# A change to a kernel

A Trainium2 kernel in raw Bass. Each change is traced through the code before it is run; then its result is given, and at the end why.

## The inputs

From the reference program:

~~~python
D_MODEL = 1024
BATCH = 1
SEQ = 512
DEPTH = 1
ATTN_WIDTH = D_MODEL // 2
ATTN_HEAD_DIM = 64
ATTN_QK_DIM = ATTN_HEAD_DIM // 2
ATTN_HEADS = ATTN_WIDTH // ATTN_HEAD_DIM
POOL_WIDTH = D_MODEL // 4
POOL_WINDOWS = (2, 4, 8, 16)
POOL_GROUPS = len(POOL_WINDOWS)
POOL_GROUP_DIM = POOL_WIDTH // POOL_GROUPS
CONV_WIDTH = D_MODEL // 4
CONV_GROUPS = 4
CONV_K = 3
MIX_WIDTH = ATTN_WIDTH + POOL_WIDTH + CONV_WIDTH
IN_WIDTH = 3 * ATTN_WIDTH + POOL_WIDTH + 3 * CONV_WIDTH
D_FF = ((8 * D_MODEL // 3 + 255) // 256) * 256
Q_BLOCK = 128
EPS = 1e-6
HEAD_DIM = 64
NA_HEADS = 8
NB_HEADS = 8
NB_KV_HEADS = 2
GRID_W = 64
NA_KH_MAX = 8
NA_KW = 16
WIN = 128
BLOCK = 128
ROPE_THETA = 10000.0
D_FF_2 = 2816
WIDTH_A = NA_HEADS * HEAD_DIM
WIDTH_BQ = NB_HEADS * HEAD_DIM
WIDTH_BKV = NB_KV_HEADS * HEAD_DIM
D_IN = 3 * WIDTH_A + WIDTH_BQ + 2 * WIDTH_BKV + 2 * D_MODEL
_drawn_inputs = setup_inputs
def setup_inputs(seed=0):
    out = dict(first_inputs(seed))
    for name, value in second_inputs(seed + 1).items():
        if name != "x":
            out[name + "_2"] = value
    return out
def setup_inputs(seed=0):
    import zlib
    import numpy as np
    out = dict(_drawn_inputs(seed))
    spreads = {}
    factors = {'lambda_q1': 8.0,
     'lambda_k1': 8.0,
     'lambda_q2': 5.505,
     'lambda_k2': 8.0,
     'ffn1_norm_2': 6.576,
     'mix_norm_2': 8.0,
     'na_rpb_2': 8.0,
     'sink_logit_2': 8.0,
     'ffn2_norm_2': 19.583,
     'final_norm_2': 7.539}
    for name, (base, spread) in spreads.items():
        noise = np.random.default_rng([zlib.crc32(name.encode()), seed]).standard_normal(out[name].shape)
        drawn = base * np.exp(spread * noise) if base else spread * noise
        out[name] = __import__('jax').numpy.asarray(drawn.astype(out[name].dtype))
    for name, factor in factors.items():
        out[name] = (out[name] * factor).astype(out[name].dtype)
    return out
~~~

## The kernel

This version passes the check below. Parts that the changes do not touch are left out, as marked.

~~~python
from contextlib import ExitStack, contextmanager
import concourse.bass as bass
import numpy as np
from concourse import mybir
P = 128
T = 512
D = 1024
KD = D // P
TT = T // P
FF = 2816
KF = FF // P
HALF = KF // 2
H = 8
DQ1 = 32
DH = 64
GRID = 64
NEAR_ROWS, NEAR_COLS = 8, 16
DR = 2 * NEAR_ROWS - 1
DC = 2 * NEAR_COLS - 1
WIN = 128
EPS = 1e-6
# ... lines 22 to 37 left out
SH1, SC1, GT1, SH2, SC2, GT2 = (KD * j for j in range(6))
N_MOD = 6 * KD
# ... lines 40 to 72 left out
def repeat(eng, times, slopes):
    before = [(c, c.n, s) for c, s in slopes]
    with eng.Fori(0, times) as i:
        for c, _, s in before:
            c.i, c.slope = i, s
        yield i
    for c, n, s in before:
        assert c.n - n == s, (c.n - n, s)
        c.n, c.i = n + s * times, None
def program(nc, ins, out):
    ctx = ExitStack()
    with ctx:
        def sem(name):
            return ctx.enter_context(nc.semaphore(name))
        BASE = 16512
        END = nc.sbuf_usable_end
        area = {"at": BASE}
        def place(name, shape, dt=F32, at=None):
            size = int(np.prod(shape[1:])) * BYTES
            size += -size % 32
            where = area["at"] if at is None else at
            if at is None:
                area["at"] += size
                assert area["at"] <= END, (name, area["at"], END)
            return nc.alloc_sbuf_tensor_at(name, list(shape), dt, offset=where)
        def region(start, limit, items):
            at, got = start, []
            for name, shape, dt in items:
                size = int(np.prod(shape[1:])) * BYTES
                got.append(place(name, shape, dt, at))
                at += size + (-size % 32)
# ... lines 104 to 111 stand in the diff
        w_lo = place("w_lo", [P, 2, HALF * P], F32R)
        ident = place("ident", [P, P])
        turn_m = place("turn_m", [P, P])
        rows = place("rows", [P, P])
        vcol = place("vcol", [P, P])
        modc = place("modc", [P, N_MOD])
        scale1 = place("scale1", [P, KD])
        scale2 = place("scale2", [P, KD])
        gff = place("gff", [P, KD])
        cact = place("cact", [P, KD])
        small = place("small", [P, 32])
# ... lines 123 to 128 left out
        acc = place("acc", [P, 2, T])
        sq = place("sq", [P, 2, 2, T])
        rs = place("rs", [P, T])
        rs_half = place("rs_half", [P, T])
        rs_fin = place("rs_fin", [P, T])
        OVER = area["at"]
        BIG_SIZE = 2 * KF * T * BYTES
        BIG = END - BIG_SIZE
        BIG -= BIG % 32
# ... lines 138 to 153 stand in the diff
            ("v1_lo", [P, TT, T], F32R), ("wt_hi", [P, 2, TT, 2 * P], F32R),
            ("wt_lo", [P, 2, TT, 2 * P], F32R), ("o1", [P, 4, T], F32), ("p1", [P, 3, 2, T], F32),
            ("alibi", [P, 2, 2 * T - P], F32), ("dist", [P, 2 * T - P], F32)])
        y_side = place("y_side", [P, 4, T], F32, at1)
        assert at1 + 4 * T * BYTES <= BIG_END
        (pool_u, pool_s, pool_d, conv_c, conv_u, wpool_bd), _ = region(OVER, BIG, [
            ("pool_u", [P, T + 16], F32), ("pool_s", [P, 2, T + 16], F32), ("pool_d", [P, T], F32),
            ("conv_c", [P, 2, T], F32), ("conv_u", [P, 2, T + 2], F32), ("wpool_bd", [P, 2, P], F32)])
# ... lines 162 to 168 left out
        (qa, ka, va_hi, va_lo, qb, vb_hi, vb_lo, near, wt2_hi, wt2_lo, za, p2), _ = region(BIG2, END, [
            ("qa", [P, 4, T], F32), ("ka", [P, 4, T], F32), ("va_hi", [P, TT, T], F32R),
            ("va_lo", [P, TT, T], F32R), ("qb", [P, 4, T], F32), ("vb_hi", [P, TT, P], F32R),
            ("vb_lo", [P, TT, P], F32R), ("near", [P, 2, DR - 1, GRID], F32),
            ("wt2_hi", [P, 2, TT, 2 * P], F32R), ("wt2_lo", [P, 2, TT, 2 * P], F32R),
            ("za", [P, KD, T], F32), ("p2", [P, 3, T], F32)])
# ... lines 175 to 181 left out
        (t_sa, t_sb, t_m), _ = region(WT_AT + 2 * size4 + KD * T * BYTES, END, [
            (n, [P, T], F32) for n in ("t_sa", "t_sb", "t_m")])
        o_tok = place("o_tok", [P, TT, D], at=BIG)
        psum = ctx.enter_context(nc.psum_tensor("psum", [P, 8, T], F32))
        n_rpb = ins["rpb"].shape[0]
        rpb_rows = nc.dram_tensor("rpb_rows", (GRID, n_rpb), F32, kind="Internal").ap()
        S_V, S_Q0, S_MIX1 = 0, 4, 6
        S_OUT1 = 20
        S_GU = [28, 88, 198]
        S_DN = [72, 132, 242]
# ... lines 192 to 198 stand in the diff
            return HALF if any(a <= s < a + 2 * KD for a in S_DN) else KD
        def pieces_of(s):
# ... lines 201 to 207 stand in the diff
        rows_landed, x_landed, const_landed = sem("rows_landed"), sem("x_landed"), sem("const_landed")
        lam_landed, dist_landed, table_landed = sem("lam_landed"), sem("dist_landed"), sem("table_landed")
        rpb_copied = sem("rpb_copied")
# ... lines 211 to 217 stand in the diff
        lam_exp, lam_prod = sem("lam_exp"), sem("lam_prod")
        cact_set, x_rms, xn_set, mod_set, x_root = sem("cact_set"), sem("x_rms"), sem("xn_set"), sem("mod_set"), sem("x_root")
        h_high, h_ready = sem("h_high"), sem("h_ready")
        v_high = sem("v_high")
        alibi_set, expd, combined, wt_high = sem("alibi_set"), sem("expd"), sem("combined"), sem("wt_high")
        pads_set, pooled, conv_ready, conved, wpool_set = sem("pads_set"), sem("pooled"), sem("conv_ready"), sem("conved"), sem("wpool_set")
        side_set, o_squared, sub_scaled, y_set = sem("side_set"), sem("o_squared"), sem("sub_scaled"), sem("y_set")
        squared, summed, acc_clear = sem("squared"), sem("summed"), sem("acc_clear")
        cols_set, scale_set, root2 = sem("cols_set"), sem("scale_set"), sem("root2")
        scaled_x = sem("scaled_x")
        gate_scaled, gate_act, hid_set, hid_high, hid_ready = (sem(n) for n in (
            "gate_scaled", "gate_act", "hid_set", "hid_high", "hid_ready"))
        x_new = sem("x_new")
        roped, y2_high = sem("roped"), sem("y2_high")
# ... lines 232 to 240 left out
        bank, before, full, free_at = {}, {}, {}, {}
        last_turn, n_full, n_free = {}, [0] * 8, [0] * 8
        def plan(name, b, complete=None, read=None):
            if complete is None:
                n_full[b] += 1
                complete = (filled[b], n_full[b])
            if read is None:
                n_free[b] += 1
                read = (emptied[b], n_free[b])
            bank[name], before[name], full[name], free_at[name] = b, last_turn.get(b), complete, read
            last_turn[b] = name
        def plan_slab(name, b, s, read=None):
            plan(name, b, (w_used, s + 1), read)
        plan("vectors", 7)
        for k in range(KD):
# ... lines 256 to 264 stand in the diff
        plan_slab(("slab", S_Q0 + 1), 6, S_Q0 + 1)
        for u in range(UN1):
            for m in range(2):
# ... lines 268 to 279 stand in the diff
            plan(("sum", name), 6)
            if two:
                plan(("scale", name), 7)
                plan(("scale2", name), 6, read=(scale_set, nth))
            else:
                plan(("scale", name), 7, read=(scale_set, nth))
        def plan_ffn(f):
            for n in range(KF):
# ... lines 288 to 293 stand in the diff
        for n in range(KD):
            plan_slab(("out1", n), 4 + n % 2, S_OUT1 + n, (x_new, NEW_X["out1"] + n + 1))
        plan_scale("ffn0", 1)
# ... lines 297 to 327 left out
        def along(value, n, i=None, step=1):
# ... lines 329 to 332 left out
        N_CONSTS = 7
# ... lines 334 to 344 left out
        def wait_filled(eng, name, n=None, i=None, step=1):
            key = name if n is None else (*name, n)
            s_, v = full[key]
            if i is not None:
                v = along(lambda m: full[(*name, m)][1], n, i, step)
            eng.wait_ge(s_, v)
            return bank[key]
        def wait_emptied(eng, name):
            eng.wait_ge(*free_at[name])
        block = ctx.enter_context(nc.Block())
        @block.tensor
        def _(pe):
            def bank_of(name):
                return bank[name]
            def take(name, n=None, i=None, step=1):
                key = name if n is None else (*name, n)
                if i is not None:
                    key = (*name, n)
                    assert before[key] == (*name, n - step)
                    pe.wait_ge(free_at[key][0], along(lambda m: free_at[(*name, m)][1], n - step, i, step))
                elif before[key] is not None:
                    pe.wait_ge(*free_at[before[key]])
                return bank[key]
# ... lines 368 to 386 left out
            pe.transpose(psum[:, 7, 0:N_ROWS], rows[0:N_ROWS, :], ident[0:N_ROWS, 0:N_ROWS]).then_inc(filled[7], 1)
            pe.wait_ge(x_landed, 16 * TT)
            for src, name in ((x_tok, "x"), (xn_tok, "xn")):
                for k in range(KD):
                    if name == "xn" and k == 0:
                        pe.wait_ge(xn_set, TT)
                    b = take((name, k))
                    for i in range(TT):
# ... lines 395 to 421 stand in the diff
                    b = take(("v1", i)) if s == S_V else i
                    for j in range(2):
                        k = 2 * (s - S_V) + j
# ... lines 425 to 429 left out
                last.then_inc(w_used, 1)
            def whole(name, s, xs=hs, ready=None):
# ... lines 432 to 434 left out
                last.then_inc(w_used, 1)
# ... lines 436 to 446 left out
            for t in range(UN1 + 4):
# ... lines 448 to 461 left out
                if 0 <= u < UN1:
# ... lines 463 to 466 left out
                    last.then_inc(filled[b], 1)
                if t >= 5 and t % 2:
# ... lines 469 to 475 left out
                    b = take(("o1", g))
                    for kt in range(TT):
# ... lines 478 to 483 stand in the diff
                    for c2, src in enumerate((pool_d, pool_t)):
                        b = take(("pool", c2))
                        pe.matmul(psum[:, b, :], wpool_bd[:, c2, :], src[:, :], start=True, stop=True)\
                          .then_inc(filled[b], 1)
            b = take("sub_sum")
            pe.wait_ge(consts_set, N_CONSTS)
            for c in range(4):
                pe.wait_ge(o_squared, c + 1)
                for i in range(TT):
# ... lines 493 to 498 stand in the diff
                for i in range(TT):
                    for j in range(2):
                        at = 8 * i + 2 * c + j
                        last = pe.matmul(psum[DH * j:DH * j + DH, b, P * i:P * i + P],
                                         rsub[:, at:at + 1].to_broadcast([P, DH]), ident[:, :], start=True, stop=True)
                last.then_inc(filled[b], 1)
            ys = YS
            def out_proj(key, s0, xs, js, ready):
                def two(n0, i=None):
                    for n in (n0, n0 + 1):
                        await_slab(s0 + n, i, 2)
                        b = take((key,), n, i, 2)
                        chunk(psum[:, b, :], s0 + n, js, xs, ready).then_inc(w_used, 1)
# ... lines 512 to 532 left out
            def ffn(f, between):
                s0 = S_GU[f]
                h0 = 8 * GEN[f"ffn{f}"]
                def pair(n, i=None):
                    for key, sl in (("gate", 0), ("up", 1)):
                        await_slab(s0 + 2 * n + sl, i, 2)
                        b = take((key, f), n, i)
                        chunk(psum[:, b, :], s0 + sl, range(KD), hs, (h_ready, h0)).then_inc(w_used, 1)
                        if n == 0 and sl == 0:
                            between()
                def down_pair(n0, i=None):
                    for n in (n0, n0 + 1):
                        for half in range(2):
                            s = S_DN[f] + 2 * n + half
                            await_slab(s, i, 4)
                            b = take(("down", f), n, i, 2) if half == 0 else bank_of(("down", f, n))
                            ks = range(HALF * half, HALF * half + HALF)
                            chunk(psum[:, b, :], s, range(HALF), [(hid_hi[:, k, :], hid_lo[:, k, :]) for k in ks],
                                  (hid_ready, KF * f + HALF * half), half == 0, half == 1).then_inc(w_used, 1)
                pair(0)
# ... lines 553 to 558 stand in the diff
            ffn(0, lambda: None)
            def scale_ffn1():
                token_sums("ffn1", "down0", 2)
                spread(("scale", "ffn1"), 8, 2)
                spread(("scale2", "ffn1"), 4, 3)
# ... lines 564 to 670 left out
            for i in range(TT):
                for half in range(2):
# ... lines 673 to 677 left out
                    last.then_inc(filled[b], 1)
        @block.sync
        def _(sp):
# ... lines 681 to 699 stand in the diff
            def load(s, src, j0=0, j1=KD, n=P):
                sp.dma_start(raw(s, j0, j1, n), src).then_inc(raw_landed[s % 2], 16)
            w1 = ins["w_in"][0].rearrange("(k p) n -> p k n", p=P)
# ... lines 703 to 711 left out
            def columns(s0, w):
                src = w.rearrange("(k p) n -> p k n", p=P)
# ... lines 714 to 717 left out
            def ffn(f, w_gate, w_up, w_down):
                gate, up = (w.rearrange("(k p) n -> p k n", p=P) for w in (w_gate, w_up))
                with repeat(sp, KF, []) as i:
                    for n, src in enumerate((gate, up)):
                        free(S_GU[f] + n, i, 2)
                        load(S_GU[f] + n, src[:, :, bass.ds(i * P, P)])
                down = w_down.rearrange("(k p) n -> p k n", p=P)
                with repeat(sp, KD, []) as i:
                    for n in range(2):
                        free(S_DN[f] + n, i, 2)
                        load(S_DN[f] + n, down[:, HALF * n:HALF * n + HALF, bass.ds(i * P, P)], 0, HALF)
# ... lines 729 to 763 left out
            for i in range(TT):
                for side in tok_set:
                    sp.wait_ge(side, i + 1)
                sp.dma_start(out[0, P * i:P * i + P, :], o_tok[:, i, :]).then_inc(out_landed, 16)
            sp.wait_ge(out_landed, 16 * TT)
        @block.scalar
        def _(act):
            act.dma_start(ident[:, :], ins["k_ident"]).then_inc(const_landed, 16)
            act.dma_start(turn_m[:, :], ins["k_turn"]).then_inc(const_landed, 16)
            for name, n in VECTORS:
                r = ROW_OF[name]
                act.dma_start(rows[r:r + n, :], ins[name]).then_inc(rows_landed, 16)
            for n, name in enumerate(("lambda_q1", "lambda_q2", "lambda_k1", "lambda_k2")):
                act.dma_start(lamrow[:, DQ1 * n:DQ1 * n + DQ1], ins[name].to_broadcast([P, DQ1]))\
                   .then_inc(lam_landed, 16)
            act.dma_start(sink, ins["sink_logit_2"].to_broadcast([P, H])).then_inc(lam_landed, 16)
            act.dma_start(dist[:, :], ins["k_dist"]).then_inc(dist_landed, 16)
            for c in range(2):
                act.dma_start(count_sb[c], ins["k_count"][:, c, :]).then_inc(count_landed, 16)
            def split_high(s, i=None, step=1):
                act.wait_ge(raw_landed[s % 2], along(lambda m: landed_at[m], s, i, step))
                if s >= 2:
                    act.wait_ge(w_used, s - 1 if i is None else i * step + s - 1)
                n = tiles_of(s) * P
                act.activation(w_hi[:, s % 2, 0:n], w_raw[:, s % 2, 0:n], ACT.Identity).then_inc(w_high, 1)
            wait_emptied(act, "vectors")
            c0 = ROW_OF["c"]
            act.activation(cact[:, :], vcol[:, c0:c0 + KD], ACT.Silu).then_inc(cact_set, 1)
            act.wait_ge(x_landed, 16 * TT)
            for i in range(TT):
                if i:
                    act.wait_ge(x_rms, i)
                act.activation(junk[:, :], x_tok[:, i, :], ACT.Square, accum_out=rcol[:, i:i + 1]).then_inc(x_rms, 1)
            act.wait_ge(x_rms, TT)
            act.wait_ge(consts_set, N_CONSTS)
            act.activation(rcol[:, 4:8], rcol[:, 0:4], ACT.Sqrt, bias=eps, scale=1.0 / D).then_inc(x_root, 1)
            act.wait_ge(lam_prod, 1)
            act.activation(lamrow[:, 194:196], lamrow[:, 192:194], ACT.Exp).then_inc(lam_exp, 1)
# ... lines 802 to 813 stand in the diff
                               scale=scale1[:, k:k + 1]).then_inc(h_high, 1)
                if k == 0:
                    split_high(0)
            def alibi_table(h):
# ... lines 818 to 820 left out
                else:
                    act.wait_ge(dist_landed, 16)
# ... lines 823 to 917 left out
            def out_chunks(phase, s0, col=None):
                with repeat(act, KD // 2, []) as i:
                    for n in range(2):
# ... lines 921 to 923 left out
                        if col is not None:
                            next_h(n, i, 2, col_of(col, n, i, 2))
                        square(n, i)
            out_chunks("out1", S_OUT1)
            def root(name):
# ... lines 929 to 934 stand in the diff
                               scale=scale2[:, k:k + 1]).then_inc(h_high, 1)
            def ffn(f, between, down, last=False):
                s0 = S_GU[f]
                def pair(n, i=None):
                    split_high(s0 + 2 * n + 1, i, 2)
                    if n == 0:
                        between()
                    if f == 0:
                        b = wait_filled(act, ("gate", f), n, i)
                        act.activation(t_silu[:, :], psum[:, b, :], ACT.Silu).then_inc(gate_act, 1)
                    else:
                        v = KF * (f - 1) + n + 1
                        act.wait_ge(gate_scaled, v if i is None else i + v)
                        act.activation(t_silu[:, :], t_gate[:, :], ACT.Silu).then_inc(gate_act, 1)
                    split_high(s0 + 2 * n + 2, i, 2)
                    v = KF * f + n + 1
                    act.wait_ge(hid_set, v if i is None else i + v)
                    act.activation(hid_hi[:, slot_of(n, i), :], t_hid[:, :], ACT.Identity).then_inc(hid_high, 1)
                pair(0)
                with repeat(act, KF - 2, []) as i:
                    pair(1, i)
                pair(KF - 1)
                def down_pair(n0, i=None):
                    for n in (n0, n0 + 1):
                        s = S_DN[f] + 2 * n
                        wait_summed(f"down{f}", n, i, 2 if f == 0 else 1)
                        split_high(s + 1, i, 4)
                        if not (last and n == KD - 1):
                            split_high(s + 2, i, 4)
                        down(n, i)
                with repeat(act, KD // 2 - 1, []) as i:
                    down_pair(0, i)
                down_pair(KD - 2)
            def down0(n, i):
# ... lines 969 to 999 left out
            for t in range(UN2 + 5):
# ... lines 1001 to 1019 left out
                if t < UN2:
                    windowed, _, _, _, head, kts = unit2(t)
# ... lines 1022 to 1050 left out
        def _(dve):
            steps = Count()
            def done(ins_):
# ... lines 1054 to 1060 stand in the diff
            dve.tensor_copy(vcol[:, 0:N_ROWS], psum[:, b, 0:N_ROWS]).then_inc(emptied[b], 1)
            dve.wait_ge(lam_landed, 80)
            done(dve.tensor_tensor(lamrow[:, 128:192], lamrow[:, 0:64], lamrow[:, 64:128], ALU.mult))
            dve.tensor_reduce(lamrow[:, 192:194], lamrow[:, 128:192].rearrange("p (a d) -> p a d", a=2),
                              mybir.AxisListType.X, ALU.add).then_inc(lam_prod, 1)
            dve.tensor_scalar(neg_sink, sink, -1.0, None, ALU.mult).then_inc(lam_set, 1)
            dve.wait_ge(lam_exp, 1)
            dve.scalar_tensor_tensor(out=neg_lam, in0=lamrow[:, 195:196], scalar=-LAMBDA_INIT, in1=lamrow[:, 194:195],
                                     op0=ALU.add, op1=ALU.subtract).then_inc(lam_set, 1)
            dve.wait_ge(emptied[7], 1)
            s0 = ROW_OF["g_subln"]
            dve.tensor_scalar(sub8[:, :], vcol[:, s0:s0 + 4], 1.0 - LAMBDA_INIT, None, ALU.mult).then_inc(lam_set, 1)
            g0, f0 = ROW_OF["g_final"], ROW_OF["ffn1_norm_2"]
            dve.tensor_tensor(gff[:, :], vcol[:, g0:g0 + KD], vcol[:, f0:f0 + KD], ALU.mult).then_inc(lam_set, 1)
            dve.wait_ge(x_root, 1)
            done(dve.reciprocal(rcol[:, 8:12], rcol[:, 4:8]))
            for i in range(TT):
                dve.tensor_scalar(xn_tok[:, i, :], x_tok[:, i, :], rcol[:, 8 + i:9 + i], None, ALU.mult).then_inc(xn_set, 1)
# ... lines 1079 to 1090 stand in the diff
                dve.tensor_tensor(w_lo[:, s % 2, 0:n], w_raw[:, s % 2, 0:n], w_hi[:, s % 2, 0:n].bitcast(F32),
                                  ALU.subtract).then_inc(w_ready, 1)
# ... lines 1093 to 1099 stand in the diff
                                       ALU.mult, ALU.add))
                low(h_lo[:, k, :], hm[:, m, :], h_hi[:, k, :], k)
                if k == 0:
# ... lines 1103 to 1105 left out
            for i in range(TT):
                b = bank[("v1", i)]
                dve.wait_ge(v_high, i + 1)
                dve.tensor_tensor(v1_lo[:, i, :], psum[:, b, :], v1_hi[:, i, :].bitcast(F32), ALU.subtract)\
                   .then_inc(emptied[b], 1)
# ... lines 1111 to 1116 stand in the diff
                    j = t // 2 - 1
                    kind, c = KINDS1[j]
                    if kind == "xc":
# ... lines 1120 to 1122 left out
                        dve.tensor_tensor(conv_u[:, c, 1:T + 1], psum[:, b, :], conv_c[:, c, :], ALU.mult)\
                           .then_inc(emptied[b], 1)
                    elif kind == "bg":
                        dve.wait_ge(conved, c + 1)
                        b = wait_filled(dve, ("slab", S_MIX1 + j))
                        dve.tensor_tensor(y_side[:, 2 + c, :], psum[:, b, :], conv_c[:, c, :], ALU.mult)\
                           .then_inc(emptied[b], 1)
# ... lines 1130 to 1148 left out
                if 0 <= u < UN1:
# ... lines 1150 to 1155 left out
                    dve.scalar_tensor_tensor(out=p1[:, n, 0, :], in0=p1[:, n, 0, :], scalar=st[:, 4:5],
                                             in1=p1[:, n, 1, :], op0=ALU.mult, op1=ALU.add).then_inc(combined, 1)
                if t == UN1:
                    for n, c in enumerate((2, 3)):
                        low(h_lo[:, 4 + c, :], y_side[:, c, :], h_hi[:, 4 + c, :], 8 + n)
            for c in range(2):
# ... lines 1162 to 1167 stand in the diff
                dve.scalar_tensor_tensor(out=k1[:, c, :], in0=o1[:, c, :], scalar=sub8[:, c:c + 1], in1=psum[:, b, :],
                                         op0=ALU.mult, op1=ALU.mult).then_inc(y_set, 1)
                dve.wait_ge(y_set, c + 1)
# ... lines 1171 to 1173 left out
            def wait_new(phase, n, i, step):
                v = NEW_X[phase] + n + 1
                dve.wait_ge(x_new, v if i is None else i * step + v)
            def add_gated(name, phase, n, i, gt):
                b = wait_filled(dve, name, n, i, 2)
                at = slot_of(n, i, 2)
                dve.scalar_tensor_tensor(out=x[:, at, :], in0=psum[:, b:b + 1, :], scalar=modc[:, slot_of(gt + n, i, 2)],
                                         in1=x[:, at, :], op0=ALU.mult, op1=ALU.add).then_inc(x_new, 1)
                wait_new(phase, n, i, 2)
            def next_low(phase, gen, n, i, col):
# ... lines 1184 to 1186 left out
                dve.scalar_tensor_tensor(out=h_lo[:, at, :], in0=x[:, at, :], scalar=col, in1=h_hi[:, at, :].bitcast(F32),
                                         op0=ALU.mult, op1=ALU.subtract).then_inc(h_ready, 1)
# ... lines 1189 to 1192 left out
            def token_scale(name):
                wait_emptied(dve, ("sum", name))
                dve.reciprocal(rcol[:, 4:8], rcol[:, 0:4]).then_inc(cols_set, 1)
            def take_scale(name):
                b = wait_filled(dve, ("scale", name))
                dve.tensor_copy(rs[:, :], psum[:, b, :]).then_inc(scale_set, 1)
                dve.wait_ge(*free_at[("scale", name)])
# ... lines 1200 to 1205 stand in the diff
                dve.tensor_tensor(hm[:, k % 2, :], x[:, k, :], rs[:, :], ALU.mult).then_inc(scaled_x, 1)
                dve.wait_ge(scaled_x, k + 1)
                dve.wait_ge(h_high, 8 * GEN["ffn0"] + k + 1)
                done(dve.tensor_scalar(hm[:, k % 2, :], hm[:, k % 2, :], scale2[:, k:k + 1],
                                       modc[:, SH2 + k:SH2 + k + 1], ALU.mult, ALU.add))
                low(h_lo[:, k, :], hm[:, k % 2, :], h_hi[:, k, :], 8 * GEN["ffn0"] + k)
            def ffn(f, between, before_down, down, last=False):
                s0 = S_GU[f]
                def pair(n, i=None):
                    split_low(s0 + 2 * n + 1, i, 2)
                    if n == 0:
                        between()
                    if f:
                        b = wait_filled(dve, ("gate", f), n, i)
                        dve.tensor_tensor(t_gate[:, :], psum[:, b, :], rs[:, :], ALU.mult).then_inc(gate_scaled, 1)
                    split_low(s0 + 2 * n + 2, i, 2)
                    v = KF * f + n + 1
                    dve.wait_ge(gate_act, v if i is None else i + v)
                    b = wait_filled(dve, ("up", f), n, i)
                    dve.tensor_tensor(t_hid[:, :], psum[:, b, :], t_silu[:, :], ALU.mult).then_inc(hid_set, 1)
                    dve.wait_ge(hid_set, v if i is None else i + v)
                    dve.wait_ge(hid_high, v if i is None else i + v)
                    at = slot_of(n, i)
                    dve.tensor_tensor(hid_lo[:, at, :], t_hid[:, :], hid_hi[:, at, :].bitcast(F32), ALU.subtract)\
                       .then_inc(hid_ready, 1)
                pair(0)
                with repeat(dve, KF - 2, []) as i:
                    pair(1, i)
                pair(KF - 1)
                before_down()
                def down_pair(n0, i=None):
                    for n in (n0, n0 + 1):
                        s = S_DN[f] + 2 * n
                        split_low(s + 1, i, 4)
                        if not (last and n == KD - 1):
                            split_low(s + 2, i, 4)
                        down(n, i)
                with repeat(dve, KD // 2 - 1, []) as i:
                    down_pair(0, i)
                down_pair(KD - 2)
# ... lines 1246 to 1252 stand in the diff
                dve.wait_ge(cols_set, 2)
                done(dve.tensor_tensor(rcol[:, 12:16], ms2[:, :], rcol[:, 8:12], ALU.mult))
                dve.tensor_tensor(rcol[:, 12:16], rcol[:, 12:16], rcol[:, 8:12], ALU.mult).then_inc(root2, 1)
                dve.wait_ge(root2, 2)
                done(dve.reciprocal(rcol[:, 4:8], rcol[:, 0:4]))
                dve.tensor_tensor(rcol[:, 4:8], rcol[:, 4:8], rcol[:, 8:12], ALU.mult).then_inc(cols_set, 1)
                b = wait_filled(dve, ("scale", "ffn1"))
                dve.tensor_copy(rs_fin[:, :], psum[:, b, :]).then_inc(emptied[b], 1)
                b = wait_filled(dve, ("scale2", "ffn1"))
                dve.tensor_copy(rs[:, :], psum[:, b, :]).then_inc(scale_set, 1)
                dve.wait_ge(*free_at[("scale2", "ffn1")])
                done(dve.tensor_scalar(rs_half[:, :], rs[:, :], 0.5, None, ALU.mult))
            def final_norm():
                for k in range(KD):
                    last = dve.scalar_tensor_tensor(out=x[:, k, :], in0=x[:, k, :], scalar=vcol[:, g0 + k:g0 + k + 1],
# ... lines 1268 to 1295 left out
            for i in range(TT):
                last = dve.scalar_tensor_tensor(out=vb_lo[:, i, :], in0=psum[:, b, P * i:P * i + P],
# ... lines 1298 to 1322 left out
            for t in range(UN2 + 5):
                if t < UN2 and t % 4 == 0:
                    split_low(S_MIX2 + t // 4 + 1)
                if 4 <= t <= UN2 and t % 4 == 0:
# ... lines 1327 to 1331 left out
                    else:
                        dst = ka[:, j // 2, :] if j < 8 else za[:, j - 8, :]
# ... lines 1334 to 1415 left out
        def _(pool):
            steps = Count()
            def done(ins_):
# ... lines 1419 to 1424 stand in the diff
            for g in range(4):
                r = DH * (g % 2)
                pool.dma_start(wpool_bd[r:r + DH, g // 2, r:r + DH], ins["w_pool"][0, g]).then_inc(wpool_landed, 16)
            done(pool.memset(pool_u[:, :], 0.0))
# ... lines 1429 to 1431 left out
            pool.memset(small[:, 24:25], 0.0).then_inc(wpool_set, 1)
# ... lines 1433 to 1436 left out
            for c, dst in enumerate((pool_d, pool_t)):
# ... lines 1438 to 1444 left out
                for half in range(2):
                    r = slice(DH * half, DH * half + DH)
# ... lines 1447 to 1452 stand in the diff
                taps = [vcol[:, w0 + 2 * j + c:w0 + 2 * j + c + 1] for j in range(3)]
                done(pool.tensor_scalar(conv_c[:, c, :], conv_u[:, c, 0:T], taps[0], None, ALU.mult))
                for j in (1, 2):
                    done(pool.tensor_scalar(pool_s[:, 0, 0:T], conv_u[:, c, j:T + j], taps[j], None, ALU.mult))
                    last = pool.tensor_tensor(conv_c[:, c, :], conv_c[:, c, :], pool_s[:, 0, 0:T], ALU.add)
# ... lines 1458 to 1461 left out
            def sums(phase, clear, kinds=1):
                if clear:
                    wait_filled(pool, ("sum", clear))
                    done(pool.memset(acc[:, 0:kinds, :], 0.0))
                else:
                    pool.memset(acc[:, 0:kinds, :], 0.0).then_inc(summed, SUM0)
                    pool.wait_ge(summed, SUM0)
                with repeat(pool, KD // 2, []) as i:
                    for n in range(2):
                        for m in range(kinds):
                            v = SQUARES[phase] + kinds * n + m + 1
# ... lines 1473 to 1479 stand in the diff
                pool.dma_start(dst[:, :], ins[name]).then_inc(table_landed, 16)
            sums("down1", "ffn1")
            pool.wait_ge(x_new, NEW_X["down1"] + KD)
            pool.dma_start(cos_sb[:, :], ins["k_cos"]).then_inc(table_landed, 16)
            def near_load(h):
                for odd in range(2):
                    at = PAD + h * DR * DC + (1 - odd) * DC + NEAR_COLS - 1
                    src = bass.AP(tensor=rpb_rows.tensor, offset=at, ap=[[n_rpb - 1, GRID], [DC, DR - 1], [1, GRID]])
                    pool.dma_start(near[GRID * odd:GRID * odd + GRID, h % 2, :, :], src).then_inc(near_landed[h % 2], 16)
# ... lines 1489 to 1501 left out
def kernel(**inputs):
# ... lines 1503 to 1516 left out
    ins = {k[3:]: nc.dram_tensor(k, v.shape, mybir.dt.from_np(v.dtype), kind="ExternalInput").ap()
# ... lines 1518 to 1522 left out
~~~

## The check

Each version is built for the chip and then run in the instruction-level simulator with its race detector on. The run must end, and the outputs must be finite and agree with the reference within bounds. A version can fail by a data race, a semaphore race, a deadlock, NaN or inf, wrong values, a read of memory that it has not written, or a refusal by the build. The simulator fills memory that was never written with NaN and refuses most reads of bytes that still belong to an earlier tile.

## Change 1, to the kernel above

~~~diff
--- before.py
+++ after.py
@@ -104,8 +104,10 @@
                 assert at <= limit, (name, at, limit)
             return got, at
         x = place("x_res", [P, KD, T])
+        x_tok = place("x_tok", [P, TT, D], at=area["at"])
         o_scaled = place("o_scaled", [P, KD, T], at=area["at"])
         h_hi = place("h_hi", [P, KD, T], F32R)
+        xn_tok = place("xn_tok", [P, TT, D], at=area["at"])
         h_lo = place("h_lo", [P, KD, T], F32R)
         w_raw = place("w_raw", [P, 2, HALF * P])
         w_hi = place("w_hi", [P, 2, HALF * P], F32R)
@@ -138,16 +140,16 @@
         BIG_END = BIG + BIG_SIZE
         eps = small[:, 0:1]
         mean_d = small[:, 1:2]
-        one = small[0:1, 2:3]
+        one_col = small[:, 2:3]
         neg_lam = small[:, 3:4]
         sink = small[:, 4:12]
         neg_sink = small[:, 14:22]
         mean_h = small[:, 12:14]
         (hid_hi, hid_lo), _ = region(BIG, BIG_END, [("hid_hi", [P, KF, T], F32R), ("hid_lo", [P, KF, T], F32R)])
         (t_gate, t_silu, t_hid), _ = region(OVER, BIG, [(n, [P, T], F32) for n in ("t_gate", "t_silu", "t_hid")])
-        (x_tok, xn_tok, xn_t, mod_row), at0 = region(BIG, BIG_END, [
-            ("x_tok", [P, TT, D], F32), ("xn_tok", [P, TT, D], F32), ("xn_t", [P, KD, T], F32),
-            ("mod_row", [1, N_MOD * P], F32)])
+        (xn_t, ada_w), _ = region(BIG, BIG_END, [("xn_t", [P, KD, T], F32), ("ada_w", [P, 4, KD * T], F32)])
+        ada_row = sq[:, :, :, :].rearrange("p a b t -> p a (b t)")
+        mod_acc = acc[:, :, :].rearrange("p a t -> p (a t)")
         (junk, hm), _ = region(OVER, BIG, [("junk", [P, D], F32), ("hm", [P, 2, T], F32)])
         (q1, k1, v1_hi, v1_lo, wt_hi, wt_lo, o1, p1, alibi, dist), at1 = region(BIG, BIG_END, [
             ("q1", [P, 4, T], F32), ("k1", [P, 4, T], F32), ("v1_hi", [P, TT, T], F32R),
@@ -192,7 +194,7 @@
         S_PROJ2, S_QB, S_MIX2 = 148, 154, 158
         S_MERGE, S_OUT2 = 174, 190
         N_SLABS = 258
-        N_ADA = N_MOD
+        MOD_STEP = {10: GT1 // KD, 22: SH2 // KD}
         UN1, UN2 = 32, 64
         N_MIX1 = S_OUT1 - S_MIX1
         def tiles_of(s):
@@ -201,7 +203,7 @@
             if S_QB <= s < S_QB + 4:
                 return 2
             return 3 if S_MERGE <= s < S_OUT2 and s % 2 else 1
-        landed_at, total = [], [N_ADA // 2 * 16] * 2
+        landed_at, total = [], [0, 0]
         for s_ in range(N_SLABS):
             total[s_ % 2] += 16 * pieces_of(s_)
             landed_at.append(total[s_ % 2])
@@ -211,7 +213,10 @@
         wpool_landed, count_landed, out_landed = sem("wpool_landed"), sem("count_landed"), sem("out_landed")
         raw_landed = [sem("raw_landed0"), sem("raw_landed1")]
         near_landed = [sem("near_landed0"), sem("near_landed1")]
-        ada_used, w_high, w_ready, w_used = sem("ada_used"), sem("w_high"), sem("w_ready"), sem("w_used")
+        ada_landed = [sem(f"ada_landed{j}") for j in range(4)]
+        row_landed = [sem("row_landed0"), sem("row_landed1")]
+        mod_summed = sem("mod_summed")
+        w_high, w_ready, w_used = sem("w_high"), sem("w_ready"), sem("w_used")
         filled = [sem(f"bank_filled{b}") for b in range(8)]
         emptied = [sem(f"bank_emptied{b}") for b in range(8)]
         consts_set, lam_set = sem("consts_set"), sem("lam_set")
@@ -256,9 +261,7 @@
             plan(("x", k), k % 4)
         for k in range(KD):
             plan(("xn", k), 4 + k % 3)
-        for r in range(N_ADA // 4):
-            plan(("ada", r), r % 2, (ada_used, 4 * r + 4))
-        plan("mod", 7)
+        plan(("mod", 0), 7)
         for i in range(TT):
             plan_slab(("v1", i), i, S_V + 3)
         plan_slab(("slab", S_Q0), 7, S_Q0)
@@ -268,12 +271,15 @@
                 plan(("s1", u, m), 2 * (u % 2) + m)
             plan(("t1", u), 4 + u % 2)
         for g in range(UN1 // 2):
+            if 2 * g + 4 in MOD_STEP:
+                plan(("mod", MOD_STEP[2 * g + 4]), 6)
             plan(("o1", g), 6)
         for s_ in range(S_MIX1, S_OUT1):
             plan_slab(("slab", s_), 7, s_)
         plan(("pool", 0), 0)
         plan(("pool", 1), 1)
         plan("sub_sum", 7)
+        plan(("mod", SC2 // KD), 7)
         for c in range(4):
             plan(("sub", c), c, read=(y_set, c + 1))
         def plan_scale(name, nth, two=False):
@@ -288,6 +294,8 @@
                 m, s = KF * f + n + 1, S_GU[f] + 2 * n
                 plan_slab(("gate", f, n), 4 if n == 0 else 0, s, (gate_scaled, m - KF) if f else (gate_act, m))
                 plan_slab(("up", f, n), 5 if n == 0 else 1, s + 1, (hid_set, m))
+            if f == 0:
+                plan(("mod", GT2 // KD), 7)
             for n in range(KD):
                 plan_slab(("down", f, n), 2 + n % 2, S_DN[f] + 2 * n + 1,
                           (t_set, KD * (f - 1) + n + 1) if f else (x_new, NEW_X["down0"] + n + 1))
@@ -395,27 +403,22 @@
                         last = pe.transpose(psum[:, b, P * i:P * i + P], src[:, i, P * k:P * k + P], ident[:, :])
                     last.then_inc(filled[b], 1)
             pe.wait_ge(cact_set, 1)
-            def ada_rows(i=None):
-                for r in range(2):
-                    b = take(("ada",), r, None) if i is None else take(("ada",), r + 2, i, 2)
-                    for q in range(4):
-                        sl = (4 * r + q) % 2
-                        landed = 16 * ((4 * r + q) // 2 + 1)
-                        pe.wait_ge(raw_landed[sl], landed if i is None else i * 64 + 64 + landed)
-                        for k in range(KD):
-                            last = pe.matmul(psum[0:1, b, P * q:P * q + P], cact[:, k:k + 1],
-                                             w_raw[:, sl, P * k:P * k + P], start=k == 0, stop=k == KD - 1)
-                        last.then_inc(ada_used, 1)
-            ada_rows()
-            with repeat(pe, N_ADA // 8 - 1, []) as i:
-                ada_rows(i)
-            wait_emptied(pe, ("ada", N_ADA // 4 - 2))
-            wait_emptied(pe, ("ada", N_ADA // 4 - 1))
-            b = take("mod")
-            pe.wait_ge(consts_set, N_CONSTS)
-            for n in range(N_MOD):
-                last = pe.matmul(psum[:, b, n:n + 1], mod_row[0:1, P * n:P * n + P], one, start=True, stop=True)
+            b = take(("mod", 0))
+            for n in range(2 * KD):
+                if n % 4 == 0:
+                    pe.wait_ge(ada_landed[n // 4], 16)
+                for k in range(KD):
+                    at = T * k + P * (n % 4)
+                    last = pe.matmul(psum[:, b, n:n + 1], ada_w[:, n // 4, at:at + P], cact[:, k:k + 1],
+                                     start=k == 0, stop=k == KD - 1)
             last.then_inc(filled[b], 1)
+            def mod_columns(j):
+                pe.wait_ge(consts_set, N_CONSTS)
+                pe.wait_ge(mod_summed, j - 1)
+                b = take(("mod", j))
+                for n in range(KD):
+                    last = pe.matmul(psum[:, b, n:n + 1], mod_acc[:, P * n:P * n + P], one_col, start=True, stop=True)
+                last.then_inc(filled[b], 1)
             for s in range(S_V, S_V + 4):
                 await_slab(s)
                 for i in range(TT):
@@ -478,6 +481,8 @@
                         last = three(psum[:, b, 0:2 * P], v1_hi[:, kt, P * c:P * c + P], v1_lo[:, kt, P * c:P * c + P],
                                      wt_hi[:, g % 2, kt, :], wt_lo[:, g % 2, kt, :], kt == 0, kt == TT - 1)
                     last.then_inc(filled[b], 1)
+                if t in MOD_STEP:
+                    mod_columns(MOD_STEP[t])
                 if t == UN1:
                     pe.wait_ge(wpool_set, 1)
                     pe.wait_ge(pooled, 2)
@@ -493,6 +498,7 @@
                     last = pe.matmul(psum[:, b, 8 * i + 2 * c:8 * i + 2 * c + 2], q1[:, c, P * i:P * i + P], mean_h,
                                      start=True, stop=True)
             last.then_inc(filled[b], 1)
+            mod_columns(SC2 // KD)
             pe.wait_ge(sub_scaled, 1)
             for c in range(4):
                 b = take(("sub", c))
@@ -553,6 +559,8 @@
                 pair(1)
                 with repeat(pe, KF - 2, []) as i:
                     pair(2, i)
+                if f == 0:
+                    mod_columns(GT2 // KD)
                 down_pair(0)
                 with repeat(pe, KD // 2 - 1, []) as i:
                     down_pair(2, i)
@@ -681,19 +689,11 @@
             for i in range(TT):
                 sp.dma_start(x_tok[:, i, :], ins["x"][0, P * i:P * i + P, :]).then_inc(x_landed, 16)
             ada = ins["w_ada"][0].rearrange("(k p) n -> p k n", p=P)
-            for s in range(2):
-                sp.dma_start(w_raw[:, s, 0:KD * P].rearrange("p (k n) -> p k n", k=KD),
-                             ada[:, :, P * s:P * s + P]).then_inc(raw_landed[s], 16)
-            with repeat(sp, N_ADA // 2 - 1, []) as i:
-                for s in range(2):
-                    src = ada[:, :, bass.ds(i * 2 * P + P * (s + 2), P)]
-                    sp.wait_ge(ada_used, i * 2 + s + 1)
-                    sp.dma_start(w_raw[:, s, 0:KD * P].rearrange("p (k n) -> p k n", k=KD), src)\
-                      .then_inc(raw_landed[s], 16)
+            for j in range(4):
+                sp.dma_start(ada_w[:, j, :].rearrange("p (k n) -> p k n", k=KD), ada[:, :, T * j:T * j + T])\
+                  .then_inc(ada_landed[j], 16)
             def free(s, i=None, step=1):
-                if s < 2:
-                    sp.wait_ge(ada_used, N_ADA - 1 + s)
-                else:
+                if s >= 2:
                     sp.wait_ge(w_ready, s - 1 if i is None else i * step + s - 1)
             def raw(s, j0=0, j1=KD, n=P):
                 return w_raw[:, s % 2, j0 * P:j1 * P].rearrange("p (k n) -> p k n", n=n)
@@ -802,12 +802,7 @@
             for k in range(KD):
                 b = wait_filled(act, ("x", k))
                 act.activation(x[:, k, :], psum[:, b, :], ACT.Identity).then_inc(emptied[b], 1)
-            with repeat(act, N_ADA // 8, []) as i:
-                for r in range(2):
-                    b = wait_filled(act, ("ada",), r, i, 2)
-                    act.activation(mod_row[0:1, bass.ds(i * 8 * P + 4 * P * r, 4 * P)], psum[0:1, b, :], ACT.Identity)\
-                       .then_inc(emptied[b], 1)
-            act.wait_ge(mod_set, 2)
+            act.wait_ge(mod_set, 1)
             for k in range(KD):
                 wait_emptied(act, ("xn", k))
                 act.activation(h_hi[:, k, :], xn_t[:, k, :], ACT.Identity, bias=modc[:, SH1 + k:SH1 + k + 1],
@@ -929,6 +924,7 @@
                 b = wait_filled(act, ("sum", name))
                 act.activation(rcol[:, 0:4], psum[:, b, 0:4], ACT.Sqrt, bias=eps).then_inc(emptied[b], 1)
             root("ffn0")
+            act.wait_ge(mod_set, 2)
             for k in range(KD):
                 act.wait_ge(scaled_x, k + 1)
                 act.activation(h_hi[:, k, :], hm[:, k % 2, :], ACT.Identity, bias=modc[:, SH2 + k:SH2 + k + 1],
@@ -1054,7 +1050,7 @@
                 ins_.then_inc(dve_step, 1)
                 steps.n += 1
                 dve.wait_ge(dve_step, steps.now())
-            for at, value in ((eps, EPS), (mean_d, 1.0 / D), (one, 1.0), (small[0:DH, 12:13], 1.0 / DH),
+            for at, value in ((eps, EPS), (mean_d, 1.0 / D), (one_col, 1.0), (small[0:DH, 12:13], 1.0 / DH),
                               (small[DH:P, 12:13], 0.0), (small[0:DH, 13:14], 0.0), (small[DH:P, 13:14], 1.0 / DH)):
                 dve.memset(at, value).then_inc(consts_set, 1)
             b = wait_filled(dve, "vectors")
@@ -1079,12 +1075,16 @@
             for k in range(KD):
                 b = wait_filled(dve, ("xn", k))
                 dve.tensor_copy(xn_t[:, k, :], psum[:, b, :]).then_inc(emptied[b], 1)
-            b = wait_filled(dve, "mod")
-            dve.tensor_tensor(modc[:, :], psum[:, b, 0:N_MOD], vcol[:, 0:N_MOD], ALU.add).then_inc(emptied[b], 1)
-            wait_emptied(dve, "mod")
-            for dst, at, g in ((scale1, SC1, "g_mix"), (scale2, SC2, "g_ffn")):
+            def mod_group(j, n):
+                b = wait_filled(dve, ("mod", j))
+                dve.tensor_tensor(modc[:, KD * j:KD * j + n], psum[:, b, 0:n], vcol[:, KD * j:KD * j + n], ALU.add)\
+                   .then_inc(emptied[b], 1)
+                wait_emptied(dve, ("mod", j))
+            def mod_scale(dst, at, g):
                 dve.scalar_tensor_tensor(out=dst[:, :], in0=modc[:, at:at + KD], scalar=1.0,
                                          in1=vcol[:, ROW_OF[g]:ROW_OF[g] + KD], op0=ALU.add, op1=ALU.mult).then_inc(mod_set, 1)
+            mod_group(0, 2 * KD)
+            mod_scale(scale1, SC1, "g_mix")
             def split_low(s, i=None, step=1):
                 dve.wait_ge(w_high, s + 1 if i is None else i * step + s + 1)
                 n = tiles_of(s) * P
@@ -1093,7 +1093,7 @@
             def low(dst, whole_, high, n, i=None, step=1):
                 dve.wait_ge(h_high, n + 1 if i is None else i * step + n + 1)
                 dve.tensor_tensor(dst, whole_, high.bitcast(F32), ALU.subtract).then_inc(h_ready, 1)
-            dve.wait_ge(mod_set, 2)
+            dve.wait_ge(mod_set, 1)
             for k in range(KD):
                 m = k % 2
                 done(dve.tensor_scalar(hm[:, m, :], xn_t[:, k, :], scale1[:, k:k + 1], modc[:, SH1 + k:SH1 + k + 1],
@@ -1111,6 +1111,8 @@
             split_low(5)
             split_low(6)
             for t in range(UN1 + 5):
+                if t - 1 in MOD_STEP:
+                    mod_group(MOD_STEP[t - 1], KD)
                 if t < 2 * N_MIX1 and t % 2 == 0:
                     split_low(S_MIX1 + t // 2 + 1)
                 if 2 <= t <= 2 * N_MIX1 and t % 2 == 0:
@@ -1162,6 +1164,8 @@
                 low(h_lo[:, 4 + c, :], y_side[:, c, :], h_hi[:, 4 + c, :], 10 + c)
             wait_emptied(dve, "sub_sum")
             dve.reciprocal(rsub[:, :], rsub[:, :]).then_inc(sub_scaled, 1)
+            mod_group(SC2 // KD, KD)
+            mod_scale(scale2, SC2, "g_ffn")
             wait_emptied(dve, ("o1", UN1 // 2 - 1))
             for c in range(4):
                 b = wait_filled(dve, ("sub", c))
@@ -1200,6 +1204,7 @@
                 done(dve.tensor_scalar(rs_half[:, :], rs[:, :], 0.5, None, ALU.mult))
             token_scale("ffn0")
             take_scale("ffn0")
+            dve.wait_ge(mod_set, 2)
             for k in range(KD):
                 if k >= 2:
                     dve.wait_ge(h_ready, 8 * GEN["ffn0"] + k - 1)
@@ -1246,7 +1251,7 @@
             def down0(n, i):
                 add_gated(("down", 0), "down0", n, i, GT2)
                 next_low("down0", GEN["ffn1"], n, i, gff[:, slot_of(n, i, 2)])
-            ffn(0, lambda: None, lambda: None, down0)
+            ffn(0, lambda: None, lambda: mod_group(GT2 // KD, KD), down0)
             def scale_ffn1():
                 wait_emptied(dve, ("sum", "ffn1"))
                 dve.reciprocal(rcol[:, 8:12], rcol[:, 0:4]).then_inc(cols_set, 1)
@@ -1419,6 +1424,28 @@
                 ins_.then_inc(pool_step, 1)
                 steps.n += 1
                 pool.wait_ge(pool_step, steps.now())
+            rows_loaded = [0, 0]
+            def mod_row(j, k):
+                pool.dma_start(ada_row[:, k % 2, :], ins["w_ada"][0, P * k:P * k + P, D * j:D * j + D])\
+                    .then_inc(row_landed[k % 2], 16)
+            def mod_products(j):
+                for k in range(KD):
+                    if k + 1 < KD:
+                        mod_row(j, k + 1)
+                    rows_loaded[k % 2] += 16
+                    pool.wait_ge(row_landed[k % 2], rows_loaded[k % 2])
+                    if k == 0:
+                        done(pool.tensor_scalar(mod_acc, ada_row[:, 0, :], cact[:, 0:1], None, ALU.mult))
+                    else:
+                        last = pool.scalar_tensor_tensor(out=mod_acc, in0=ada_row[:, k % 2, :], scalar=cact[:, k:k + 1],
+                                                         in1=mod_acc, op0=ALU.mult, op1=ALU.add)
+                        if k + 1 < KD:
+                            done(last)
+                last.then_inc(mod_summed, 1)
+                pool.wait_ge(mod_summed, j - 1)
+            mod_row(GT1 // KD, 0)
+            pool.wait_ge(cact_set, 1)
+            mod_products(GT1 // KD)
             pool.dma_start(rpb_rows, ins["rpb"].unsqueeze(0).to_broadcast([GRID, n_rpb])).then_inc(rpb_copied, 16)
             pool.wait_ge(h_ready, KD)
             done(pool.memset(wpool_bd[:, :, :], 0.0))
@@ -1447,6 +1474,9 @@
                     done(pool.tensor_tensor(dst[r, :], pool_s[r, half, 8:8 + T], count_sb[c][r, :], ALU.mult))
                 pool.tensor_tensor(dst[:, :], dst[:, :], pool_u[:, 8:8 + T], ALU.subtract).then_inc(pooled, 1)
                 pool.wait_ge(pooled, c + 1)
+            mod_row(SH2 // KD, 0)
+            wait_filled(pool, ("mod", GT1 // KD))
+            mod_products(SH2 // KD)
             w0 = ROW_OF["conv_w"]
             for c in range(2):
                 wait_emptied(pool, ("slab", S_MIX1 + KINDS1.index(("xc", c))))
@@ -1473,7 +1503,15 @@
                             pool.wait_ge(squared, i * 2 * kinds + v)
                             pool.tensor_tensor(acc[:, m, :], acc[:, m, :], sq[:, n, m, :], ALU.add).then_inc(summed, 1)
                             pool.wait_ge(summed, i * 2 * kinds + v + SUM0)
+            mod_row(SC2 // KD, 0)
+            wait_filled(pool, ("mod", SH2 // KD))
+            mod_products(SC2 // KD)
+            wait_filled(pool, ("mod", SC2 // KD))
             sums("out1", None)
+            mod_row(GT2 // KD, 0)
+            wait_filled(pool, ("sum", "ffn0"))
+            mod_products(GT2 // KD)
+            wait_filled(pool, ("mod", GT2 // KD))
             sums("down0", "ffn0", 2)
             pool.wait_ge(hid_ready, 2 * KF)
             for dst, name in ((sin_sb, "k_sin"), (band, "k_band"), (near_mask, "k_near")):
~~~

### Trace

1. Inventory, in diff order.
   - `x_tok` and `xn_tok` become aliases of `h_hi` and `h_lo`.
   - `one` becomes `one_col`, 128 partitions.
   - The BIG region now holds `xn_t` and `ada_w [P,4,4096]`. `ada_row` views `sq` and `mod_acc` views `acc`. `mod_row` goes.
   - `MOD_STEP` is {10: 2, 22: 3}. `total` starts at [0, 0].
   - Semaphores `ada_landed[4]`, `row_landed[2]` and `mod_summed` are added, and `ada_used` goes.
   - Plans: mod 0 on bank 7, mod 2 and 3 on bank 6, mod 4 and 5 on bank 7.
   - PE: direct column matmuls for groups 0 and 1, `mod_columns` for the rest, called at t=10, t=22, after sub_sum and before the down pairs.
   - SP: four 2 MiB loads. ACT: the row copies go, and the `mod_set` wait is split in two.
   - DVE: `mod_group` and `mod_scale` at five places.
   - Pool: `mod_row` and `mod_products` at four places.

2. Aliases `x_tok` on `h_hi` and `xn_tok` on `h_lo`. Each is 4·1024·4 = 16384 bytes, and `h_hi` is 8·512·4 = 16384, so sizes match. Could `h_hi[0]` be written while `x_tok` is still read? ACT writes it after its own waits on every ("x", k) bank and its own Square reads, and after `mod_set` 1, which DVE raises after reading `x_tok` for `xn_tok`. PE's ("xn", k) transposes need `xn_set` 4, so those DVE reads have completed. `h_lo[0]` is written by DVE after `wait_filled` of all eight xn banks, so every `xn_tok` read is over. Both aliases close.

3. BIG region, new layout, offsets from BIG. `xn_t` takes 0 to 16384. `ada_w` is 4·8·512·4 = 65536 bytes, so 16384 to 81920. The limit is 2·22·512·4 = 90112, so it fits. Slot j starts at 16384·(j+1), so slot 3 spans 65536 to 81920.

4. What else lives in BIG while `ada_w` is live? The attention region starts at the same BIG:
   - `q1` 0 to 8192, `k1` to 16384, `v1_hi` to 24576, `v1_lo` to 32768.
   - `wt_hi` (2·4·256·4 = 8192) to 40960, `wt_lo` to 49152, `o1` to 57344.
   - `p1` (3·2·512·4 = 12288) to 69632, `alibi` (2·896·4 = 7168) to 76800.
   - `dist` (896·4 = 3584) 76800 to 80384.

   `dist` therefore lies wholly inside slot 3 of `ada_w`. In row terms slot 3 byte 11264 onward is element 2816 to 3711, that is k = 5 to 7 of the w_ada columns 1536 to 2047.

5. When is `dist` written? ACT's prologue has `act.dma_start(dist[:, :], ins["k_dist"]).then_inc(dist_landed, 16)`. The lines above it are only other `dma_start` calls, with no wait at all. In the previous layout `x_tok`, `xn_tok` and `xn_t` filled 49152 bytes and `mod_row` 48·128·4 = 24576 more, ending at 73728, below 76800, so the early load was safe there. That reconciles the passing version.

6. When is slot 3 written and read? SP issues `sp.dma_start(ada_w[:, j, :]..., ada[:, :, T * j:T * j + T]).then_inc(ada_landed[j], 16)` for j=3 after the x loads, with no printed wait on `dist_landed`. PE reads it for n = 12 to 15 after `ada_landed[3]` ≥ 16 only. Is there any edge between the two DMAs? One is issued from SP, the other from ACT. The Trainium skill's DMA page, in the section on two DMAs not being ordered, says nothing orders DMAs across the engines and only the completion semaphore does. `dist_landed` is awaited in ACT's `alibi_table`, whose else branch has `act.wait_ge(dist_landed, 16)`, a later point that holds back neither SP nor these PE reads. So two writes to bytes 76800 to 80384 are unordered, and the `dist` write is also unordered with PE's reads. Whichever lands last, one consumer also gets the other's bytes: distances overwritten by weights, or weights overwritten by distances.

7. Slab counts. `total` starts at 0 and SP's `free(s)` for s<2 now waits for nothing. `w_raw` has no ada user left, so slabs 0 and 1 load into fresh slots. The parity counts match `landed_at`. No fault.

8. `mod_summed` values. Groups 2, 3, 4 and 5 run in that order on Pool, and the j-1 waits are 1, 2, 3 and 4. PE uses the same numbers. They agree.

9. `ada_row` slots. `mod_row(j, k + 1)` refills slot (k+1)%2. For k ≥ 1 its previous reader was product k-1, which `done` completed. For groups 3 and 4 row 0 goes to slot 0, last read by k=6 of the group before, also complete. `row_landed` gains 64 per parity per group and never has two loads in flight per semaphore. `mod_acc` is overwritten only after `wait_filled` of the previous mod bank, so PE's reads have completed. Before `sums("down0")`, ("mod", 5) is awaited too. The first `mod_acc` product reads `cact` after `cact_set`. These accesses close.

10. Banks. Mod 2 is planned just before ("o1", 3) and mod 3 before ("o1", 9). The PE branch is `t >= 5 and t % 2`, giving g = 3 at t=11 if g = (t-5)/2, so the t=10 placement agrees. DVE empties it at its t=11 start. The g expression and `KINDS1`, which decide whether Pool's new wait before the conv taps could stall a "bg" slab, are among the omitted lines, so that stays undecided.

11. Operands. Output of a mod matmul is a [128, n:n+1] column, with contraction over 128 partitions for both `ada_w` against `cact` and `mod_acc` against `one_col`. `one_col` is memset by DVE and covered by `consts_set`. Pool operands are all SBUF, so the PSUM ban is respected.

12. Weighing. The aliases and counters hold up, and the possible conv stall is undecided. The overlap of `dist` with `ada_w` slot 3 exists at the very start on every schedule, with no ordering edge between an ACT-issued and an SP-issued DMA write. The race detector should report it before any value is compared. The forecast is a data race in SBUF.

Verdict before the run: it fails with a data race (chance of passing: 4 in 100).

### Result

The version was refused by the build.

~~~text
ValueError: I-10009: Engine Pool is invalid for TensorScalarPtr instruction. Must be DVE. A scalar_tensor_tensor runs only on the Vector engine (DVE), and the compiler refuses the program. Use nc.vector.scalar_tensor_tensor
  line 1558, in kernel: program(nc, ins, out)
  line 1420, in program: @block.gpsimd
  line 1448, in _: mod_products(GT1 // KD)
  line 1440, in mod_products: last = pool.scalar_tensor_tensor(out=mod_acc, in0=ada_row[:, k % 2, :], scalar=cact[:, k:k + 1],
~~~

## Trying a fix

The build refuses `pool.scalar_tensor_tensor`, which line 1440 traces when line 1448 calls `mod_products(GT1 // KD)`: that operation exists only on DVE. The change wrote it for k = 1 to 7; the k = 0 `tensor_scalar` was accepted. Step 11 checked only the operands' memory. A repair needs the same sum from Pool operations: multiply the row slot in place, wait, then add it to `mod_acc`. This keeps the work on Pool, and no other printed Pool line has the slip. The refusal hides the fault of step 6: ACT's early `dist` load writes bytes 76800 to 80384 of BIG, inside slot 3 of `ada_w`. That load has to follow PE's reads, so it moves behind ACT's wait for `mod_set` 1.

~~~diff
--- before.py
+++ after.py
@@ -778,5 +778,4 @@
                    .then_inc(lam_landed, 16)
             act.dma_start(sink, ins["sink_logit_2"].to_broadcast([P, H])).then_inc(lam_landed, 16)
-            act.dma_start(dist[:, :], ins["k_dist"]).then_inc(dist_landed, 16)
             for c in range(2):
                 act.dma_start(count_sb[c], ins["k_count"][:, c, :]).then_inc(count_landed, 16)
@@ -804,4 +803,5 @@
                 act.activation(x[:, k, :], psum[:, b, :], ACT.Identity).then_inc(emptied[b], 1)
             act.wait_ge(mod_set, 1)
+            act.dma_start(dist[:, :], ins["k_dist"]).then_inc(dist_landed, 16)
             for k in range(KD):
                 wait_emptied(act, ("xn", k))
@@ -1438,6 +1438,6 @@
                         done(pool.tensor_scalar(mod_acc, ada_row[:, 0, :], cact[:, 0:1], None, ALU.mult))
                     else:
-                        last = pool.scalar_tensor_tensor(out=mod_acc, in0=ada_row[:, k % 2, :], scalar=cact[:, k:k + 1],
-                                                         in1=mod_acc, op0=ALU.mult, op1=ALU.add)
+                        done(pool.tensor_scalar(ada_row[:, k % 2, :], ada_row[:, k % 2, :], cact[:, k:k + 1], None, ALU.mult))
+                        last = pool.tensor_tensor(mod_acc, mod_acc, ada_row[:, k % 2, :], ALU.add)
                         if k + 1 < KD:
                             done(last)
~~~

Pool already runs both replacement forms for the conv taps. `done` separates the product from the add, and a slot is refilled only after its add has completed. `mod_set` 1 follows DVE's read of bank 7, hence PE's last read of `ada_w`, so the `dist` load is ordered; `alibi_table` still waits for it. The remaining risk lies in left-out lines: other early users of `sq`, `acc` or BIG, and the conv stall of step 10. A pass is more likely than not. Chance of passing: 72 in 100.

The patched version passed the check.

The run confirms that Pool accepts the two-step product and add, and that the patched program, not run on a chip, passes. The patch cures the fault and gives up the fused instruction and the early `dist` load. No run tested that move alone, so step 6's race rests on the code. The cause's "checked only the operands' memory" fits the Pool sentence alone: step 11 also checked the output column, contraction and `consts_set`. Nor did the repair need Pool operations: the message itself offers `nc.vector.scalar_tensor_tensor`, so staying on Pool was a choice that leaves this work off DVE.

## Why change 1 failed

The deciding rule comes from the message: an instruction kind must be one that the issuing engine accepts, wherever its operands lie. Before the change every printed `scalar_tensor_tensor` was issued on `dve`, and the printed Pool arithmetic used `tensor_scalar` and `tensor_tensor`. The new helper is the first printed code to put the fused form on Pool.

On a chip. The build refuses this version, so no program exists and nothing reaches a chip.

The trace in hindsight. Step 11 went wrong on Pool. With "Pool operands are all SBUF, so the PSUM ban is respected" it tested the memory of the operands and assumed that Pool accepts the instruction itself. The printed contrast between the engines called for an engine check; the exact rule is in the message.

Step 12 then ranked the race first, although a build refusal precedes any simulated access. The byte counts of steps 4 to 6 recount correctly, and no ordering edge is printed there. Step 6 overstated the outcome with "Whichever lands last, one consumer also gets the other's bytes": a `dist` load that lands after PE's reads of slot 3 leaves both consumers right, though still unordered. That second fault was never run alone. The patched version does not have it: its `dist` load follows `act.wait_ge(mod_set, 1)`, which comes after PE's reads of `ada_w`. Step 10's open doubt about a stall is answered only by that version's pass.

To carry over. When a change adds instructions to an engine's queue, check each instruction kind against that engine before checking operands, memory or order; a fused `scalar_tensor_tensor` on Pool stops the build ahead of any race.
